# Two-layer RWKV, retention and gated-unit mixer with feed-forward network

A Trainium2 kernel in Tile, and a series of changes to it. Each change is traced through the code, then its result is given.

Each of the `L` layers projects its input, mixes it through RWKV, retention and gated-unit branches, merges the three and runs a feed-forward network. In `rwkv` a loop walks eight chunks of 64 tokens; four values of `m` and two of `h` name eight heads, each head on one half of the partitions. Per chunk, the sums in `Q[:, 1]` go to `xb`, products with the solved triangle in `GB` give `U`, and `U` completes the output sums in `P1` and the next state sums in `Qn`, from which VectorE updates `St`. These sums live in PSUM tiles of tag `sm`, one 2 KiB bank each. Tile supplies the waits between engines, `po` keeps chosen instructions in written order, and `fill` draws units of other projections from `self.filler` into the gaps.

## The inputs

The reference program's inputs, by name, type and shape:

~~~text
x: float32 [1, 512, 1024]
norm1_g: float32 [2, 1024]
w_in: float32 [2, 1024, 7424]
rw_mu: float32 [2, 1792]
rw_w0: float32 [2, 512]
rw_w_up: float32 [2, 64, 512]
rw_a0: float32 [2, 512]
rw_a_up: float32 [2, 64, 512]
rw_g_up: float32 [2, 128, 512]
rw_k_k: float32 [2, 512]
rw_k_a: float32 [2, 512]
rw_r_k: float32 [2, 8, 64]
rw_lnx_g: float32 [2, 8, 64]
rw_lnx_b: float32 [2, 8, 64]
sg_ln_g: float32 [2, 512]
sg_ln_b: float32 [2, 512]
sg_w_s: float32 [2, 4, 128, 128]
sg_b: float32 [2, 4, 128]
w_branch: float32 [2, 3, 512, 1024]
w_out: float32 [2, 1024, 1024]
norm2_g: float32 [2, 1024]
ffn_w_up: float32 [2, 1024, 5632]
ffn_conv_w: float32 [2, 3, 5632]
ffn_conv_b: float32 [2, 5632]
ffn_w_down: float32 [2, 2816, 1024]
final_g: float32 [1024]
~~~

## The kernel

This version passes the check below. Parts that the changes do not touch are left out, as marked.

~~~python
import math
from contextlib import ExitStack, nullcontext, suppress
import numpy as np
import concourse.bass as bass
from concourse import mybir
F32 = mybir.dt.float32
F32R = mybir.dt.float32r
AF = mybir.ActivationFunctionType
ALU = mybir.AluOpType
AX = mybir.AxisListType
ADD, SUB, MUL, POW, MAX = ALU.add, ALU.subtract, ALU.mult, ALU.pow, ALU.max
L = 2
D = 1024
S = 512
NC = 4
NFF = 22
DFF = 2816
RWC, RETC, SGC = 1792, 1536, 1024
NU, NR, NFP = 31, 16, 39
FIRST = (12, 4, 0, 8)
FILL = (36, 2, 1)
KEPT = 6
PRE = {(0, "f", 2): 0, (0, "f", 4): 1, (0, "f", 6): 2, (0, "f", 8): 3, (0, "d", 0): 4, (0, "d", 1): 5, (0, "d", 2): 6, (0, "d", 3): 7,
       (0, "d", 4): 8, (0, "d", 5): 9, (0, "d", 6): 10}
SEQ = "0 H 0 S 0 U S U S 0 S 0 0 S 2 2 Y 0 0 2 1 2 1 2 1 2 1 2 1 2 1 1 1"
NRAW = 3
AHEAD = {None: 2, "p": 4, "r": 3, "f": 3, "u": 5, "q": 4}
DEEP = 6
EXP_HALF = math.exp(-0.5)
PC = {}
# ... lines 31 to 35 left out
NPC = _o
CC = {}
# ... lines 38 to 41 left out
NCC = _o
class Emit:
    def __init__(self, ctx, tc, a, plan=None):
# ... lines 45 to 48 left out
        tp = lambda n, b, **k: ctx.enter_context(tc.tile_pool(name=n, bufs=b, **k))
# ... lines 50 to 58 left out
    def nm(self, s):
        self.cnt += 1
        return f"{s}_{self.cnt}"
    def u(self, shape=(128, 512), dt=F32, n="u"):
        return self.up.tile(list(shape), dt, name=self.nm(n), tag="u")
    def acc(self, shape=(128, 512)):
        return self.pa.tile(list(shape), F32, name=self.nm("acc"), tag="acc")
    def sm(self, shape=(128, 512)):
        return self.ps.tile(list(shape), F32, name=self.nm("sm"), tag="sm")
    def small(self, shape, n="s", bufs=None):
        kw = {} if bufs is None else {"bufs": bufs}
        return self.sp.tile(list(shape), F32, name=self.nm(n), tag=n, **kw)
    def rw(self, shape, n, bufs):
        return self.rwp.tile(list(shape), F32, name=self.nm(n), tag=n, bufs=bufs)
    def r(self, shape=(128, 512), dt=F32, n="r"):
        return self.rg.tile(list(shape), dt, name=self.nm(n), tag="r")
# ... lines 75 to 94 left out
    def kept(self, i):
        if self.keep:
            self.tc.keep_in_program_order(i)
    def load(self, u, queue=None):
        name, l, i, c0, n, _ = u
        raw = self.u(n="wr") if u[5] in ("q", "u") and self.nraw % 2 else self.wp.tile([128, 512], F32, name=self.nm("wr"), tag="wr", bufs=NRAW)
        src = self.tsum[i] if name == "tsum" else self.a[name][l, i]
        with self.tc.high_priority():
            self.kept((queue or self.nc.sync).dma_start(raw[:, :n], src[:, c0:c0 + n]))
        self.raws.append(raw)
        self.nraw += 1
    def part(self, u):
        raw, n, pool = self.raws.pop(0), u[4], u[5]
        self.turn = (self.turn + 1) % 5 if pool in ("p", "q") else 4
        if pool is None or self.turn < 3:
            hi, lo = [self.wp.tile([128, 512], F32R, name=self.nm(t), tag=t, bufs=3) for t in ("wh", "wl")]
        else:
            hi, lo = [{"f": self.f, "r": self.r, "u": self.u, "p": self.u, "q": self.u}[pool](dt=F32R, n=t) for t in ("sh", "sl")]
        with self.tc.high_priority() if pool in (None, "p", "q") else nullcontext():
            self.kept(self.nc.scalar.copy(hi[:, :n], raw[:, :n]))
            self.kept(self.nc.vector.tensor_tensor(lo[:, :n], raw[:, :n], hi[:, :n], op=SUB))
        self.parts.append((hi, lo))
        self.npart += 1
    def split(self, src, al=None):
        al = al or self.u
        hi, lo = al(dt=F32R, n="hi"), al(dt=F32R, n="lo")
        self.nc.scalar.copy(hi, src)
        self.nc.vector.tensor_tensor(lo, src, hi, op=SUB)
        return hi, lo
    def mm3(self, ps, w, x, start, stop, **kw):
        (wh, wl), (xh, xl) = w, x
        def mm(*x, **y):
            i = self.nc.tensor.matmul(*x, **y, **kw)
            if self.pin:
                self.tc.keep_in_program_order(i)
        mm(ps, wh, xl, start=start, stop=False)
        mm(ps, wh, xh, start=False, stop=False)
        mm(ps, wl, xh, start=False, stop=stop)
    def matF(self, ps, w, xs):
        for _ in self.matFg(ps, w, xs):
            pass
    def matFg(self, ps, w, xs):
        K = len(xs)
        for k0 in range(0, K, 4):
            nk = min(4, K - k0)
            hi, lo = self.unit(*w[:3], w[3] + k0 * 128, nk * 128)
            for j in range(nk):
                k = k0 + j
                sl = slice(j * 128, j * 128 + 128)
                self.mm3(ps, (hi[:, sl], lo[:, sl]), xs[k], k == 0, k == K - 1)
            yield
    def colF(self, l, idx):
        ps = self.acc()
        self.matF(ps, ("wall", l, idx, 0), self.h)
        return ps
    def supK(self, l, idx):
        pss = [self.acc() for _ in range(NC)]
        for k in range(8):
            w = self.unit("wall", l, idx + k // 2, k % 2 * 512)
            xh, xl = self.h[k]
            for c in range(NC):
                cs = slice(c * 128, c * 128 + 128)
                self.mm3(pss[c], (xh[:, cs], xl[:, cs]), w, k == 0, k == 7)
            if k < 7:
                yield
        return pss
    def supT(self, l, idx):
        w = []
        for cs in ((0, 1), (2, 3)):
            pss = [self.acc() for _ in cs]
            for k in range(8):
# ... lines 166 to 168 left out
                for ps, c in zip(pss, cs):
                    self.mm3(ps, (xh[:, c * 128:c * 128 + 128], xl[:, c * 128:c * 128 + 128]), w[k], k == 0, k == 7)
                if cs[0] and k in (2, 5):
                    yield None, None
            for c in cs:
                yield c, pss[c % 2]
    def norm_z(self, st, xj, gname):
        g = self.p(gname, len(st["z"]))
        hi, lo = self.u(dt=F32R, n="hi"), self.u(dt=F32R, n="lo")
        if self.keep and not st["z"]:
            self.kept(self.nc.vector.tensor_scalar(hi, xj, g, None, op0=MUL))
        else:
            self.kept(self.nc.scalar.activation(hi, xj, AF.Copy, scale=g))
        self.kept(self.nc.vector.scalar_tensor_tensor(lo, xj, g, hi, op0=MUL, op1=SUB))
        st["z"].append((hi, lo))
    def norm_sq(self, st, xj):
        sq = self.u(n="sq")
        self.kept(self.nc.scalar.activation(sq, xj, AF.Square))
        if st["acc"] is not None:
            self.kept(self.nc.vector.tensor_tensor(sq, st["acc"], sq, op=ADD))
        st["acc"] = sq
    def turned(self, o, T, t, q):
        self.nc.vector.transpose(T.rearrange("p (f j d) -> p j f d", j=4, d=32), t.rearrange("p (j f d) -> p j f d", j=4, d=32))
        d = self.trip(T, q)
        for f in range(4):
            q.dma_start(o[32 * f:32 * f + 32, :].rearrange("d (a x) -> d a x", a=4), d[:, f * 128:f * 128 + 128].rearrange("(a d) x -> d a x", d=32))
    def trip(self, t, q):
        d = self.dp.tile([128, 512], F32, name=self.nm("tr"))
        q.dma_start(d, t)
        return d
    def presum(self, l, stage, m):
        if self.pre:
            q, b = self.pre.pop()
            V = self.nc.vector
# ... lines 203 to 206 left out
            for p, t in zip((7, 5, 6, 4), (b[3], b[1], b[0], b[2])):
                self.tsum[q, p] = self.dp.tile([128, 512], F32, name=self.nm("ts"))
                self.nc.gpsimd.dma_start(self.tsum[q, p], t)
        q = PRE.get((l, stage, m))
        if q is not None:
            b = self.fpre.pop(0) if stage == "f" else [self.u(n="pre") for _ in range(4)]
            for i, t in enumerate(b):
                self.nc.gpsimd.dma_start(t, self.a["wdt"][0, 2 * q + i // 2][:, i % 2 * 512:i % 2 * 512 + 512])
            self.pre.append((q, b))
    def norm_new(self):
        return {"z": [], "acc": None}
    def norm_stats(self, st):
        nc = self.nc
        pt = self.sm((128, 4))
        for c in range(NC):
            self.tc.keep_in_program_order(nc.tensor.matmul(pt[:, c:c + 1], st["acc"][:, c * 128:c * 128 + 128], self.c("ones")[:, 0:1], start=True, stop=True))
        ms = self.small((128, 4), "ms")
        nc.vector.tensor_scalar(ms, pt, 1.0 / D, 1e-6, op0=MUL, op1=ADD)
        self.rsT = self.small((128, 4), "rs")
        nc.gpsimd.tensor_tensor(self.rsT, ms, self.c("mhalf")[:, 0:4], op=POW)
    def norm_rows(self):
        pb = self.sm()
        for c in range(NC):
            self.tc.keep_in_program_order(self.nc.tensor.transpose(pb[:, c * 128:c * 128 + 128], self.rsT[:, c:c + 1].to_broadcast([128, 128]), self.c("ident")))
        self.rsF = self.small((128, 512), "rsF", bufs=1)
        self.nc.scalar.copy(self.rsF, pb)
    def norm_bcast(self, st, cols):
        nc, po = self.nc, self.tc.keep_in_program_order
        hi, lo = st["sq"]
        pb = self.sm()
        po(nc.tensor.matmul(pb, self.ones, lo, start=True, stop=False))
        po(nc.tensor.matmul(pb, self.ones, hi, start=False, stop=True))
# ... lines 239 to 241 left out
        for c in range(NC):
            cs = slice(c * 128, c * 128 + 128)
            nc.vector.reciprocal(self.rsF[:, cs], rms[:, cs])
        if cols:
# ... lines 246 to 250 left out
    def firstK(self, st):
        self.h, self.pin = st["z"], True
        pss = [self.acc() for _ in FIRST]
        for k in range(8):
            if k == 6:
                self.norm_stats(st)
            elif k == 7:
                self.norm_rows()
            hi, lo = self.unit("wk0", 0, k, 0)
            cs = [slice(i * 128, i * 128 + 128) for i in range(NC)]
            if k == 0:
                for w, x in ((hi, 0), (hi, 1), (lo, 0)):
                    for ps, s in zip(pss, cs):
                        self.tc.keep_in_program_order(self.nc.tensor.matmul(ps, w[:, s], self.h[0][x], start=w is hi and x == 0, stop=False))
                continue
            for ps, s in zip(pss, cs):
# ... lines 267 to 269 left out
    def firstF(self, l, ids, st, at):
        self.h = st["z"]
        pss = [self.acc() for _ in ids]
        gs = [self.matFg(ps, ("wall", l, i, 0), self.h) for ps, i in zip(pss, ids)]
        self.pin = True
        for i, g in enumerate(gs + gs):
            if i == at:
                self.norm_bcast(st, l and ids[0] == 12)
            next(g)
        self.pin = False
        return pss
    def c(self, n):
        i = list(CC).index(n)
        end = list(CC.values())[i + 1] if i + 1 < len(CC) else NCC
        return self.con[:, CC[n]:end]
    def p(self, n, j):
        return self.pc[:, PC[n] + j:PC[n] + j + 1]
    def run(self):
        nc, tc, a, V = self.nc, self.tc, self.a, self.nc.vector
        self.con = self.cp.tile([128, NCC], F32, name="con")
        self.pre, self.tsum = [], {}
        self.rst = self.cp.tile([128, 512], F32, name="rst")
        self.bonesR = self.cp.tile([128, 128], F32R, name="bonesR")
        self.ones = self.cp.tile([128, 128], F32R, name="ones")
# ... lines 294 to 298 left out
        first = tc.tile_pool(name="x0", bufs=1)
        x0 = first.__enter__().tile([128, 520], F32, name="x0g", tag="x0g")
# ... lines 301 to 303 left out
        with tc.high_priority():
            for j in range(8):
                q, o, i = (nc.scalar, xs[j], a["xT"][:, j, :]) if j in (1, 3) else (nc.sync, xs[j], a["xT"][:, j, :])
                tc.keep_in_program_order(q.dma_start(*((o, i) if j else (x0, a["x0g"]))))
                if self.plan and j in (0, 1, 2):
                    self.load(self.plan[self.nraw], nc.sync if j else nc.scalar)
        tc.keep_in_program_order(nc.scalar.copy(self.small((128, 1), "ms"), self.rst[:, 0:1]))
        tc.keep_in_program_order(nc.scalar.copy(self.ones, self.rst[:, 0:128]))
        for step in "z0 w z1 w z2 w z3 s0 s1 w z4 s2 z5 s3 w c z6 s4 w z7 s5 s6 s7 w w".split():
            if step == "w":
                if self.plan:
                    if self.nraw == self.npart:
                        self.load(self.plan[self.nraw])
                    self.part(self.plan[self.npart])
            elif step == "c":
                g1 = self.pc
                self.load_pc(0)
                tc.keep_in_program_order(nc.scalar.dma_start(self.con, a["con"]))
                self.pc, g1 = g1, self.pc
            elif step[0] == "z":
                self.norm_z(st, xs[int(step[1])], "n1")
            else:
# ... lines 326 to 343 left out
    def load_pc(self, l):
        self.pc = self.sp.tile([128, NPC], F32, name=self.nm("pc"), tag="pc")
        self.tc.keep_in_program_order(self.nc.scalar.dma_start(self.pc, self.a["pcols"][l]))
    def mixer(self, l, nst):
        self.pool = None
        with self.tc.tile_pool(name=f"rw{l}", bufs=1) as rp:
# ... lines 350 to 354 left out
        self.rp = self.tc.tile_pool(name=f"ff{l}", bufs=NFP)
# ... lines 356 to 375 left out
        for step in SEQ.split():
            if step == "S":
                ysg += self.ret_row(*next(rows))
            elif step == "H":
                self.ret_heads()
            elif step == "U":
                next(rest), next(rest)
            elif step == "Y":
                yret = self.ret_out()
            elif step == "0":
                mg.append(self.merge(l, 0, len(mg), yrw))
            elif step == "2":
                mg[m2] = self.merge(l, 2, m2, ysg, mg[m2])
                m2 += 1
# ... lines 390 to 392 left out
    def fillers(self, l):
        yield from self.gates(l)
        yield from self.ret_proj(l)
        self.ug = []
        yield from self.sgu_u(l, range(2))
    def gates(self, l):
        self.gd = {}
        for br in range(3):
            for m in range(8):
# ... lines 402 to 409 left out
                d = self.dp.tile([128, 512], F32, name=self.nm("gd"))
                self.nc.scalar.dma_start(d, t)
                self.gd[br, m] = d
                yield
    def fill(self, n, pin=False):
        self.pin = pin
        for _ in range(n):
            next(self.filler, None)
        self.pin = False
    def f(self, shape=(128, 512), dt=F32, n="a"):
        return self.fp.tile(list(shape), dt, name=self.nm(n), tag="a")
    def rwkv(self, l, nst):
        nc, V, A, a = self.nc, self.nc.vector, self.nc.scalar, self.a
        T, P = nc.tensor, nc.gpsimd
# ... lines 424 to 438 left out
        for i in range(2):
            wua, s = self.u(n="wua"), self.u(dt=F32R, n="wus")
            self.tc.keep_in_program_order(nc.scalar.dma_start(wua, a["wua"][l, i]))
            A.copy(s, wua)
            Ws.append((wua, s))
        ready = dict(zip(FIRST, self.firstF(l, FIRST[:3], nst, 3) if l else self.firstK(nst)))
# ... lines 445 to 447 left out
        def col(m):
            ps = ready.pop(m) if m in ready else self.colF(l, m)
            p = self.r(n="rwp")
            V.tensor_tensor(p, ps, self.rsF, op=MUL)
            t = self.r(n="rwc")
            A.activation(t, p, AF.Identity, scale=omu[:, m:m + 1])
            V.scalar_tensor_tensor(t[:, 1:], p[:, :511], self.p("mu", m), t[:, 1:], op0=MUL, op1=ADD)
            return t
        wa = col(12)
        Xs = []
        for i in range(2):
# ... lines 459 to 465 left out
            hi, lo = self.u(dt=F32R, n="hi"), self.u(dt=F32R, n="lo")
            A.copy(hi, x)
            P.tensor_tensor(lo, x, hi, op=SUB)
            Xs.append((hi, lo))
        GB = self.rwp.tile([128, 32, 128], F32, name=self.nm("GB"))
        F = self.rwp.tile([128, 4, 8], F32, name=self.nm("F"))
        xb, U, St = [self.rwp.tile([128, 4, 64], F32, name=self.nm(n)) for n in ("XB", "U", "S")]
        hv, po = [slice(0, 64), slice(64, 128)], self.tc.keep_in_program_order
        X, Y, BK, Vf, bv = [], [], [], [], []
        kc, rc = [], []
        def cols3(m):
            kc.append(col(4 + m))
            rc.append(col(m))
            Vf.append(col(8 + m))
        def prep(m):
            k, r, v = kc[m], rc[m], Vf[m]
            ms = slice(m * 128, m * 128 + 128)
            pL, pA = self.sm(), self.sm()
            for o, w, (xh, xl) in zip((pL, pA), Ws, Xs):
                T.matmul(o, w[:, ms], xl, start=True, stop=False)
                T.matmul(o, w[:, ms], xh, start=False, stop=True)
            x, y = [self.rw((128, 8, 128), n, 4) for n in ("X", "Y")]
            bk = self.rw((128, 8, 2, 64), "bk", 4)
# ... lines 489 to 517 left out
            for g in range(2):
                pB, pK = [self.sm((128, 4, 128)) for _ in range(2)]
                for j in range(4):
                    c = 4 * g + j
                    for h in range(2):
                        i = T.matmul(pK[hv[1 - h], j, :], bk[hv[h], c, 1, :], x[hv[h], c, :], start=True, stop=True)
                        if c or h:
                            po(i)
                        po(T.matmul(pB[hv[h], j, :], bk[hv[h], c, 0, :], x[hv[h], c, :], start=True, stop=True))
                A.copy(GB[:, 8 * m + 4 * g:8 * m + 4 * g + 4, :], pB)
                A.copy(y[:, 4 * g:4 * g + 4, :], pK)
            for h in range(2):
                yr, gr = y[hv[h]].rearrange("p c (a t) -> p c a t", a=2), GB[hv[h], 8 * m:8 * m + 8, 64:128]
                P.affine_select(yr, yr, [[0, 8], [1, 2], [1, 64]], ALU.is_ge, 0.0, base=-1, channel_multiplier=-1)
                P.affine_select(gr, gr, [[0, 8], [1, 64]], ALU.is_ge, 0.0, base=0, channel_multiplier=-1)
            X.append(x); Y.append(y); BK.append(bk)
        def bonus(m):
            kp, r, v = kc[m], rc[m], Vf[m]
            V.scalar_tensor_tensor(kp, r, self.p("rk", m), kp, op0=MUL, op1=MUL)
            kh, kl = self.split(kp, self.r)
            pbn = self.sm()
            po(T.matmul(pbn, self.bonesR, kl, start=True, stop=False))
            po(T.matmul(pbn, self.bonesR, kh, start=False, stop=True))
            V.tensor_tensor(kp, v, pbn, op=MUL)
            bv.append(kp)
        if l == 0:
            self.tc.keep_in_program_order(V.memset(self.rst[:, 0:512:64], 0.0))
            self.tc.keep_in_program_order(A.copy(self.bonesR, self.c("bones")))
        cols3(0)
        if l:
# ... lines 548 to 559 left out
        prep(3)
        bonus(3)
        A.activation(gd, gd, AF.Tanh, scale=0.5)
        V.tensor_scalar(gd, gd, 0.5, 0.5, op0=MUL, op1=ADD)
        def turn(o, d, head):
            n = o.shape[1] // 2
            for h in range(2):
                for j in range(2):
                    r = 64 * head(h) + 32 * j
                    nc.sync.dma_start(o[r:r + 32, :].rearrange("d (e x) -> d e x", e=2), d[hv[h], j * n:j * n + n].rearrange("(e d) x -> d e x", d=32))
        def vturn(m):
            t, o = self.r(n="vT"), self.r(n="Vt")
            V.transpose(t.rearrange("p (j c d) -> p c j d", j=2, d=32), Vf[m].rearrange("p (c j d) -> p c j d", j=2, d=32))
            turn(o, self.trip(t, nc.sync), lambda h: 1 - h)
            Vf[m] = o
        def bturn(m, g):
            t, o = self.r(n="bkT"), self.r(n="bkS")
            V.transpose(t.rearrange("p (q c d) -> p c q d", c=4, d=32), BK[m][:, 4 * g:4 * g + 4].rearrange("p c a (e d) -> p c (a e) d", d=32))
            d = self.trip(t, nc.sync)
            for a in range(2):
                turn(o[:, 256 * a:256 * a + 256], d[:, 256 * a:256 * a + 256], lambda h: h ^ a)
            back.append((BK[m][:, 4 * g:4 * g + 4].rearrange("p c a (e d) -> p a c e d", d=32), o.rearrange("p (a e c d) -> p a c e d", a=2, e=2, d=32)))
        back = []
        vop = lambda R, m, c: Vf[m][R].rearrange("p (e c d) -> p e c d", e=2, d=32)[:, :, c, :]
        for m in range(4):
            vturn(m)
        for b in range(4):
            q, R, O = b % 2, slice(32 * b, 32 * b + 32), slice(32 * (b ^ 1), 32 * (b ^ 1) + 32)
            A.copy(sw[R], pr[O, :, q::2])
            V.tensor_tensor(n2[R], pr[R, :, q::2], sw[R], op=ADD)
        n2 = n2.rearrange("p m c -> p (m c)")
        V.tensor_scalar(n2, n2, 1e-24, None, op0=MAX)
        V.reciprocal(n2, n2)
        self.pool = None
        def turns():
            for m in range(4):
                bturn(m, 0)
        self.solve(GB, n2, turns)
        yT, mh = [], [(m, h) for m in range(4) for h in range(2)]
        def mm(o, l, r, start=False):
            po(T.matmul(o, l, r, start=start, stop=True, skip_group_check=True))
        while back:
            po(A.copy(*back.pop(0)))
        self.fill(1, True)
        self.fill(FILL[2], True)
        def inner(c, Qn, Pn, S=None, Q=None, P1=None):
            for m, h in mh:
                if S is not None:
                    mm(Q[hv[h], 1, m, :], X[m][hv[h], c - 1, 0:64], S[hv[h], m, :])
                if Qn is not None:
                    mm(Qn[hv[h], 1, m, :], Y[m][hv[1 - h], c, 0:64], vop(hv[1 - h], m, c), m == 0)
            if Q is not None:
                turnX(Q)
            for m, h in mh:
                if S is not None:
                    mm(P1[hv[1 - h], 0, m, :], X[m][hv[h], c - 1, 64:128], S[hv[h], m, :])
                if Pn is not None:
                    mm(Pn[hv[1 - h], 0, m, :], Y[m][hv[1 - h], c, 64:128], vop(hv[1 - h], m, c), m == 0)
        def turnX(Q):
            po(V.tensor_copy(xb[:, 0:2], Q[:, 1, 0:2]))
            po(A.copy(xb[:, 2:4], Q[:, 1, 2:4]))
        def banks():
            return self.sm((128, 2, 4, 64)), self.sm((128, 1, 4, 64))
        Q, P1 = banks()
        inner(0, Q, P1)
        turnX(Q)
        for c in range(8):
            if c % 2 == 0:
                y = self.r(n="y")
            self.fill((2 if c else 1) * FILL[2], True)
            for i in range(2):
                if back and c > 1:
                    po(A.copy(*back.pop(0)))
                if c < 2:
                    bturn(2 * c + i, 1)
            Qn, Pn = banks() if c < 7 else (None, None)
            inner(c + 1, Qn, Pn, *((St, Q, P1) if c else ()))
            for m, h in mh:
                if c < 7:
                    mm(Qn[hv[h], 0, m, :], BK[m][hv[1 - h], c, 1, :], vop(hv[1 - h], m, c))
                mm(Q[hv[h], 0, m, :], GB[hv[h], 8 * m + c, 0:64], xb[hv[h], m, :], m == 0)
            po(A.copy(U, Q[:, 0]))
            self.fill(FILL[2], True)
            for m, h in mh:
                mm(P1[hv[1 - h], 0, m, :], GB[hv[h], 8 * m + c, 64:128], U[hv[h], m, :])
                if c < 7:
                    mm(Qn[hv[h], 0, m, :], BK[m][hv[h], c, 0, :], U[hv[h], m, :])
            Q = Qn
            if c < 7:
                f = F[:, :, c:c + 1].to_broadcast([128, 4, 64])
                if c == 0:
                    V.tensor_tensor(St, Q[:, 0], f, op=MUL)
                else:
                    V.tensor_tensor(St, St, Q[:, 0], op=ADD)
                    po(V.tensor_tensor(St, St, f, op=MUL))
            py, P1 = P1[:, 0], Pn
            yr = hv[c % 2]
            for h in range(2):
                A.copy(y[yr].rearrange("p (m h d) -> p m h d", h=2, d=64)[:, :, h, :], py[hv[1 - h]])
            if c % 2 == 0:
                continue
            h8 = lambda t: t.rearrange("p (h d) -> p h d", d=64)
            s1 = self.small((128, 8), "s1")
            V.tensor_reduce(s1, h8(y), axis=AX.X, op=ADD)
            V.tensor_scalar(s1, s1, 1.0 / 64, None, op0=MUL)
            V.tensor_tensor(h8(y), h8(y), s1.unsqueeze(2).to_broadcast([128, 8, 64]), op=SUB)
            sq = self.r(n="ysq")
            A.activation(sq, y, AF.Square)
            s2 = self.small((128, 8), "s2")
            V.tensor_reduce(s2, h8(sq), axis=AX.X, op=ADD)
            V.tensor_scalar(s2, s2, 1.0 / 64, 64e-5, op0=MUL, op1=ADD)
            rs = self.small((128, 8), "rs8")
            nc.gpsimd.tensor_tensor(rs, s2, self.c("mhalf")[:, 0:8], op=POW)
            V.tensor_tensor(h8(y), h8(y), rs.unsqueeze(2).to_broadcast([128, 8, 64]), op=MUL)
            o = self.r(n="yF")
            self.turned(o, self.r(n="yt"), y, nc.sync)
            yT.append(o)
        return yT, bv, gd
    def rwkv_out(self, l, yT, bv, gd):
        nc, V, A, T, a = self.nc, self.nc.vector, self.nc.scalar, self.nc.tensor, self.a
        gw, gx = self.split(self.gup, self.f), self.split(gd, self.f)
        self.yrw = []
        for m in range(4):
            ms = slice(m * 128, m * 128 + 128)
            t = self.f(n="yF")
            for c in range(NC):
                q = lambda x: x.rearrange("p (a d) -> p a d", d=32)
                A.activation(q(t[:, 128 * c:128 * c + 128]), yT[c].rearrange("p (a j d) -> p a j d", j=4, d=32)[:, :, m, :], AF.Identity, scale=self.p("lg", m), bias=self.p("lb", m))
            V.tensor_tensor(t, t, bv[m], op=ADD)
            pg = self.sm()
            self.mm3(pg, (gw[0][:, ms], gw[1][:, ms]), gx, True, True)
            V.tensor_tensor(t, t, pg, op=MUL)
            self.yrw.append(self.split(t, self.f))
            yield
    def solve(self, G, n2, then):
        V, A, T = self.nc.vector, self.nc.scalar, self.nc.tensor
        flat = lambda t: t.rearrange("p t s -> p (t s)")
        po = self.tc.keep_in_program_order
        grp = [slice(32 * i, 32 * i + 32) for i in range(4)]
        def diag(d):
            for i, R in enumerate(grp):
                g = G[R, :, 32 * (i % 2):32 * (i % 2) + 32]
                o, s = (d[R], g) if d is GD else (g, d[R])
                if i < 2:
                    A.copy(o, s)
                else:
                    self.nc.gpsimd.tensor_copy(o, s)
        GD = self.rw((128, 32, 32), "cs", 3)
# ... lines 708 to 710 left out
        NS = self.rw((128, 32, 32), "cs", 3)
        TS = self.rw((128, 32, 32), "cs", 3)
        TMP = self.rwp.tile([128, 288], F32, name=self.nm("TMP"))
# ... lines 714 to 726 left out
        TD = self.rw((128, 32, 32), "cs", 3)
        for e in (slice(0, 16), slice(16, 32)):
            V.transpose(TD[:, :, e].rearrange("p u s -> p s u"), TS[:, :, e].rearrange("p t s -> p s t"))
        then()
        lo = [slice(64 * h, 64 * h + 32) for h in range(2)]
        hi = [slice(64 * h + 32, 64 * h + 64) for h in range(2)]
        self.fill(FILL[0] - 1)
        TT = self.rw((128, 32, 32), "cs", 3)
        for e in (slice(0, 16), slice(16, 32)):
            po(V.transpose(TT[:, :, e].rearrange("p u t -> p t u"), TS[:, e]))
        diag(TT)
        self.fill(1)
        zs = [self.r((128, 16, 32), n="zs") for _ in range(2)]
        z = [[self.sm((128, 16, 32)) for _ in range(2)] for _ in range(2)]
        for g, i in [(g, i) for g in range(2) for i in range(16)]:
            for h in range(2):
                po(T.matmul(z[g][h][(hi, lo)[i % 2][h], i, :], G[lo[h], 16 * g + i, 32:64], TD[lo[h], 16 * g + i, :], start=True, stop=True))
        for g in range(2):
            for h in range(2):
                for e in range(2):
                    (V.tensor_copy if h else A.copy)(zs[g][hi[h], e::2], z[g][h][(hi, lo)[e][h], e::2])
        self.fill(FILL[1], True)
        pt = [[self.sm((128, 16, 32)) for _ in range(2)] for _ in range(2)]
        for g, i in [(g, i) for g in range(2) for i in range(16)]:
            for h in range(2):
                po(T.matmul(pt[g][h][(lo, hi)[i % 2][h], i, :], zs[g][hi[h], i, :], TT[hi[h], 16 * g + i, :], start=True, stop=True))
        for g in range(2):
            for h in range(2):
                for e in range(2):
                    (V.tensor_copy if h else A.copy)(G[lo[h], 16 * g + e:16 * g + 16:2, 32:64], pt[g][h][(lo, hi)[e][h], e::2])
    def ret_proj(self, l):
        nc, V, A, a = self.nc, self.nc.vector, self.nc.scalar, self.a
# ... lines 759 to 794 left out
    def tabs(self, l, c):
        t = [self.u((128, 2, 256), n="tab") for _ in range(2)]
        for i in range(2):
            self.nc.gpsimd.dma_start(t[i], self.a["rot"][:, i, c:c + 2, :])
        return t
# ... lines 800 to 817 left out
    def ret_heads(self):
        A, V = self.nc.scalar, self.nc.vector
        self.qF, self.kF = [], []
        for c in range(NC):
            t = self.r((128, 4, 4, 32), n="qF")
            A.copy(t, self.qk[c].rearrange("p (a j d) -> p j a d", j=4, d=32))
            t = t.rearrange("p j a d -> p j (a d)")
            self.qF.append(t[:, 0:2])
# ... lines 826 to 833 left out
    def ret_row(self, read, score, gates=()):
        nc, V, A, T, po = self.nc, self.nc.vector, self.nc.scalar, self.nc.tensor, self.tc.keep_in_program_order
        hv = [slice(0, 64), slice(64, 128)]
        out = [self.sgu_out(g) for g in gates]
        R, X, hd = self.R, [self.sm((128, 4, 128)) for _ in range(2)], [(j, h) for j in range(2) for h in range(2)]
        new = [True, True]
        def mm(h, i, lhsT, rhs, stop=True):
            po(T.matmul(X[h][:, i, :], lhsT, rhs, start=new[h], stop=stop, skip_group_check=True))
            new[h] = False
        if read is not None:
            v, g = self.vt[read], self.yg[read]
            for j, h in hd:
                i = 2 * j + h
                mm(h, j, self.sc[:, j, h, :], v[:, 128 * i:128 * i + 128], read == 0)
            for j, h in hd if read else ():
                mm(h, j, self.qF[read][hv[h], j, :], self.Rc[hv[h], j, :])
        if score is not None:
            for j, h in hd:
                mm(h, 2 + j, self.kF[score][hv[h], j, :], self.qF[score][hv[h], j, :])
        if read is not None:
            y = self.u((128, 2, 2, 128), n="ry")
            for h in range(2):
                A.copy(y[:, :, h, :], X[h][:, 0:2, :])
        if score is not None:
            sc = self.u((128, 2, 2, 128), n="sc")
            rm = self.c("rmask").rearrange("p (j h i) -> p j h i", h=2, i=128)
# ... lines 860 to 862 left out
            if score < NC - 1:
                kd, v = self.kd.pop(0), self.vt[score]
                pk = self.sm((128, 2, 128))
                for j, h in hd:
                    i = 2 * j + h
                    po(T.matmul(pk[hv[h], j, :], kd[:, i, :], v[:, 128 * i:128 * i + 128], start=j == 0, stop=True, skip_group_check=True))
                Rn = self.small((128, 2, 128), "R")
                for j in range(2):
# ... lines 871 to 874 left out
                self.R = Rn
        if read is not None:
            y = y.rearrange("p j h e -> p (j h) e")
            sq = self.u((128, 4, 128), n="rsq")
# ... lines 879 to 888 left out
    def ret_out(self):
        out = []
        for h in range(4):
            pt = self.sm()
            for c in range(NC):
                self.tc.keep_in_program_order(self.nc.tensor.transpose(pt[:, c * 128:c * 128 + 128], self.yg[c][:, h * 128:h * 128 + 128], self.c("ident")))
            out.append(self.split(pt, self.f))
        return out
    def sgu_v(self, l):
        nc, V, A, a = self.nc, self.nc.vector, self.nc.scalar, self.a
        self.vg = []
        for c, ps in self.supT(l, 30):
            if ps is None:
                yield
                continue
# ... lines 904 to 916 left out
    def sgu_u(self, l, gs):
        for g in gs:
            pu = self.acc()
            f = self.matFg(pu, ("wall", l, 26 + g, 0), self.h)
            next(f)
            yield
            next(f)
            ug = self.u(n="sgu")
            self.nc.vector.tensor_tensor(ug, pu, self.rsF, op=MUL)
            self.nc.scalar.activation(ug, ug, AF.Gelu)
            self.ug.append(ug)
            yield
    def sgu_bias(self):
        nc, V = self.nc, self.nc.vector
        bs = self.bs
        pb = self.sm((128, 4, 128))
        for i in (1, 0):
            nc.tensor.matmul(pb, self.ones, self.wsp[i], start=i == 1, stop=i == 0)
        for g in range(4):
            V.scalar_tensor_tensor(bs[:, g, :], pb[:, g, :], self.p("sb", g), bs[:, g, :], op0=MUL, op1=ADD)
    def sgu_out(self, g):
        V, T = self.nc.vector, self.nc.tensor
        pm = self.sm((128, 4, 128))
        for c in range(NC):
            self.tc.keep_in_program_order(T.matmul(pm[:, c, :], self.vg[c][:, g * 128:g * 128 + 128], self.ws[:, g, :], start=True, stop=True))
        t = self.u((128, 4, 128), n="sgm")
        V.scalar_tensor_tensor(t, pm, self.p("sg", g), self.bs[:, g, :].unsqueeze(1).to_broadcast([128, 4, 128]), op0=MUL, op1=ADD)
        t2 = t.rearrange("p c i -> p (c i)")
        V.tensor_tensor(t2, t2, self.ug[g], op=MUL)
        return self.split(t2, self.f)
    def merge(self, l, br, m, y, sum=None, add=None):
        nc = self.nc
        t = self.f(n="gth")
        nc.gpsimd.dma_start(t, self.gd[br, m])
        ps = self.acc()
        self.matF(ps, ("wall", l, 58 + br * 4 + m // 2, m % 2 * 512), y)
        nc.vector.scalar_tensor_tensor(t, t, 1.0, ps, op0=ADD, op1=MUL)
        if sum is None:
            return t
        (add or nc.gpsimd).tensor_tensor(sum, sum, t, op=ADD)
        return sum
# ... lines 958 to 970 left out
    def ffn_up(self, l, st, x):
# ... lines 972 to 974 left out
        def at(**kw):
            nt[0] += 1
            return (self.f if nt[0] <= NFP else self.r)(dt=F32R, n="ah")
# ... lines 978 to 981 left out
        for i in range(NFF):
            if l == 0 and i % 2 == 0 and 2 <= i <= 10:
                self.presum(l, "f", i)
            if x and i % 2 == 1 and i < 17:
                o = self.r(n="xt")
                self.turned(o, self.r(n="xT"), x[i // 2], nc.gpsimd)
                self.xt.append(o.rearrange("p (a c d) -> p c a d", c=4, d=32))
            cs = []
            self.keep = l == L - 1 and i > 1
            for j in (i, NFF + i):
                ps = first.pop(0) if first else self.colF(l, 78 + 2 * i + (j >= NFF))
# ... lines 993 to 1006 left out
            if l < L - 1:
                act.append(self.split(th, at))
            elif i % 2 == 0:
                even = th
            else:
# ... lines 1012 to 1016 left out
    def halves(self, a, b, q, at):
        V, P, h = self.nc.vector, self.nc.gpsimd, [slice(0, 256), slice(256, 512)]
        s, d = [self.wp.tile([128, 512], F32, name=self.nm(t), tag=t, bufs=3) for t in ("wh", "wl")]
        ab = self.dp.tile([128, 512], F32, name=self.nm("ab"))
        if q % 2 == 0:
            self.s4 = self.dp.tile([128, 512], F32, name=self.nm("s4"))
# ... lines 1023 to 1030 left out
    def ffn_down(self, l, act, x, st):
# ... lines 1032 to 1034 left out
        for m in range(8):
# ... lines 1036 to 1040 left out
            d = self.dp.tile([128, 512], F32, name=self.nm("xd"))
# ... lines 1042 to 1045 left out
    def last(self, act):
        nc, V, A, P, po = self.nc, self.nc.vector, self.nc.scalar, self.nc.gpsimd, self.tc.keep_in_program_order
        Q, H = NFF // 2, [slice(0, 512), slice(512, 1024)]
# ... lines 1049 to 1051 left out
        def unit(p, q):
            if p > 3:
                return self.unit("tsum", 0, (q, p), 0)
            return self.unit("wdt", 0, 2 * q + (p > 1), 512 * (p == 3))
        def prod(ps, x, at, r, w, first, end, **kw):
            cs = slice(at + 128 * r, at + 128 * r + 128)
            self.mm3(ps, (x[0][:, cs], x[1][:, cs]), w, first, end, **kw)
        def fetch(src, n):
            o = self.u(n="sp")
            po(nc.sync.dma_start(o[:, :n], src[:, :n]))
            return o, n
        def both(o, n):
            hi, lo = self.f(dt=F32R, n="hi"), self.f(dt=F32R, n="lo")
            po(A.copy(hi[:, :n], o[:, :n]))
            po(V.tensor_tensor(lo[:, :n], o[:, :n], hi[:, :n], op=SUB))
            return hi, lo
        def side(i):
            if i % 4 == 1 and i // 4 < Q:
                raws.append(fetch(act[i // 4][2], 512))
            if i % 8 == 3 and i // 8 < 5:
                raws.append(fetch(act[i // 4 + 1][3], 512))
            if i == 42:
                raws.append(fetch(act[Q - 1][3], 256))
            if i >= 8 and i % 4 == 0:
                ab.append(both(*raws.pop(0)))
            if i >= 10 and i % 8 == 2 and len(s4) < 5:
                s4.append(both(*raws.pop(0)))
        def half(ps):
            t = self.u(n="e")
            po(A.activation(t, ps, AF.Copy, scale=0.5))
            return t
        def addx(ps, h, c):
            y = self.r(n="v")
            for j in range(4):
                v = lambda t: t[:, 128 * j:128 * j + 128].rearrange("p (a d) -> p a d", d=32)
                x = self.xt[4 * h + j][:, c]
                V.scalar_tensor_tensor(v(y), v(ps), 0.5, x, op0=MUL, op1=ADD)
            return y
        def plus(y, ps, z):
            return V.scalar_tensor_tensor(y, ps, 0.5, z, op0=MUL, op1=ADD)
        def square(y, s):
            return A.activation(self.u(n="sq")[:, 0:y.shape[1]], y, AF.Square, accum_out=s)
        def factor(s, b):
            rs = self.small((128, 1), "frs", 4)
            po(A.activation(rs, s, AF.Sqrt, scale=1.0 / D, bias=b))
            po(V.reciprocal(rs, rs))
            return rs
        pss = {p: [(self.acc if p in (7, 5) else self.sm)() for _ in range(2)] for p in (7, 5, 6, 4)}
        self.pool, ab, s4, e1, f0, raws, n = "q", [], [], [], [], [], 0
        for q in range(Q):
            self.keep = q > 1
            s, t = act[q][:2]
            for p in (7, 5, 6, 4) if q < Q - 1 else (6, 7, 5, 4):
# ... lines 1105 to 1108 left out
                for r in range(2):
                    prod(pss[p][r], x, at, r, w, q == 0, q == Q - 1)
                if q == Q - 1 and p in (6, 7):
                    for r in range(2):
                        (e1 if p == 6 else f0).append(half(pss[p][r]))
# ... lines 1114 to 1118 left out
        def go3(q, r, i, w):
            h, (x, at) = parts[r][i], (s4[q // 2], q % 2 * 256 + 128 * r)
            ps = out3[r][i][:, 0:h.stop - h.start]
            self.mm3(ps, (x[0][:, at:at + 128], x[1][:, at:at + 128]), (w[0][:, h], w[1][:, h]), q == 0, q == Q - 1)
            return ps
        def go(p, q, r, w):
            if p == 3:
                for i in range(r + 1):
                    go3(q, r, i, w)
                return
            prod(out[p][r], ab[q], 256 * (p - 1), r, w, q == 0 and p > 1, q == Q - 1, skip_group_check=p == 1)
# ... lines 1130 to 1212 left out
_INV_FREQ = [float.fromhex(s) for s in (
# ... lines 1214 to 1246 left out
def _chunks(w):
    K, N = w.shape
    return w.reshape(K // 128, 128, N // 128, 128).transpose(2, 1, 0, 3).reshape(N // 128, 128, K)
def _tblock(w):
    return w.reshape(4, 2, 128, 512).transpose(0, 2, 1, 3).reshape(4, 128, 1024)
def _cols(v):
    return v.reshape(-1, 128).T
# ... lines 1254 to 1289 left out
def kernel(**inputs):
# ... lines 1291 to 1295 left out
    for last in (False, True):
        nc = _bacc.Bacc("TRN2", target_bir_lowering=False, num_devices=1)
        args = {n: nc.dram_tensor(n, v.shape, F32, kind="ExternalInput").ap() for n, v in arrays.items()}
        args["out"] = nc.dram_tensor("out", (NC, 128, D), F32, kind="ExternalOutput").ap()
# ... lines 1300 to 1309 left out
~~~

## The check

Each version is built for the chip and then run in the instruction-level simulator with its race detector on. The run must end, and the outputs must be finite and agree with the reference within bounds. A version can fail by a data race (a PSUM bank conflict among them), a semaphore race, a deadlock, NaN or inf, wrong values, a read of memory that it has not written, or a refusal by the build. The simulator fills memory that was never written with NaN and refuses most reads of bytes that still belong to an earlier tile. Tile gives a tile its slot at its first write; tiles of one tag take their slots in the order in which the code first writes them, while other ready work may be reordered; a deadlock over slots is found when the kernel is built.

## Change 1, to the kernel above

~~~diff
--- before.py
+++ after.py
@@ -602,49 +602,43 @@
             po(A.copy(*back.pop(0)))
         self.fill(1, True)
         self.fill(FILL[2], True)
-        def inner(c, Qn, Pn, S=None, Q=None, P1=None):
-            for m, h in mh:
-                if S is not None:
-                    mm(Q[hv[h], 1, m, :], X[m][hv[h], c - 1, 0:64], S[hv[h], m, :])
-                if Qn is not None:
-                    mm(Qn[hv[h], 1, m, :], Y[m][hv[1 - h], c, 0:64], vop(hv[1 - h], m, c), m == 0)
-            if Q is not None:
-                turnX(Q)
-            for m, h in mh:
-                if S is not None:
-                    mm(P1[hv[1 - h], 0, m, :], X[m][hv[h], c - 1, 64:128], S[hv[h], m, :])
-                if Pn is not None:
-                    mm(Pn[hv[1 - h], 0, m, :], Y[m][hv[1 - h], c, 64:128], vop(hv[1 - h], m, c), m == 0)
-        def turnX(Q):
-            po(V.tensor_copy(xb[:, 0:2], Q[:, 1, 0:2]))
-            po(A.copy(xb[:, 2:4], Q[:, 1, 2:4]))
-        def banks():
-            return self.sm((128, 2, 4, 64)), self.sm((128, 1, 4, 64))
-        Q, P1 = banks()
-        inner(0, Q, P1)
-        turnX(Q)
+        Q = self.sm((128, 2, 4, 64))
+        for m, h in mh:
+            mm(Q[hv[h], 1, m, :], Y[m][hv[1 - h], 0, 0:64], vop(hv[1 - h], m, 0), m == 0)
         for c in range(8):
             if c % 2 == 0:
                 y = self.r(n="y")
-            self.fill((2 if c else 1) * FILL[2], True)
+            if c:
+                self.fill(FILL[2], True)
             for i in range(2):
                 if back and c > 1:
                     po(A.copy(*back.pop(0)))
                 if c < 2:
                     bturn(2 * c + i, 1)
-            Qn, Pn = banks() if c < 7 else (None, None)
-            inner(c + 1, Qn, Pn, *((St, Q, P1) if c else ()))
-            for m, h in mh:
-                if c < 7:
-                    mm(Qn[hv[h], 0, m, :], BK[m][hv[1 - h], c, 1, :], vop(hv[1 - h], m, c))
-                mm(Q[hv[h], 0, m, :], GB[hv[h], 8 * m + c, 0:64], xb[hv[h], m, :], m == 0)
-            po(A.copy(U, Q[:, 0]))
+            P1 = self.sm((128, 2, 4, 64))
+            for m, h in mh if c else ():
+                mm(P1[hv[1 - h], 0, m, :], X[m][hv[h], c, 64:128], St[hv[h], m, :], m == 0)
+                mm(Q[hv[h], 1, m, :], X[m][hv[h], c, 0:64], St[hv[h], m, :])
+            V.tensor_copy(xb, Q[:, 1])
+            self.fill(FILL[2], True)
+            Q = self.sm((128, 2, 4, 64)) if c < 7 else None
+            for i in (0, 4, 5, 6, 7, 1, 2, 3):
+                for h in range(2):
+                    m, o = i % 4, 1 - h
+                    if c < 7 and i < 4:
+                        mm(Q[hv[h], 0, m, :], BK[m][hv[o], c, 1, :], vop(hv[o], m, c), m == 0)
+                    elif c < 7:
+                        mm(Q[hv[h], 1, m, :], Y[m][hv[o], c + 1, 0:64], vop(hv[o], m, c + 1))
+                    if i < 4:
+                        mm(P1[hv[h], 1, m, :], GB[hv[h], 8 * m + c, 0:64], xb[hv[h], m, :], c == m == 0)
+                    else:
+                        mm(P1[hv[o], 0, m, :], Y[m][hv[o], c, 64:128], vop(hv[o], m, c))
+            A.copy(U, P1[:, 1])
             self.fill(FILL[2], True)
             for m, h in mh:
                 mm(P1[hv[1 - h], 0, m, :], GB[hv[h], 8 * m + c, 64:128], U[hv[h], m, :])
                 if c < 7:
-                    mm(Qn[hv[h], 0, m, :], BK[m][hv[h], c, 0, :], U[hv[h], m, :])
-            Q = Qn
+                    mm(Q[hv[h], 0, m, :], BK[m][hv[h], c, 0, :], U[hv[h], m, :])
             if c < 7:
                 f = F[:, :, c:c + 1].to_broadcast([128, 4, 64])
                 if c == 0:
@@ -652,7 +646,7 @@
                 else:
                     V.tensor_tensor(St, St, Q[:, 0], op=ADD)
                     po(V.tensor_tensor(St, St, f, op=MUL))
-            py, P1 = P1[:, 0], Pn
+            py = P1[:, 0]
             yr = hv[c % 2]
             for h in range(2):
                 A.copy(y[yr].rearrange("p (m h d) -> p m h d", h=2, d=64)[:, :, h, :], py[hv[1 - h]])
~~~

The chunk loop is rewritten: `inner`, `turnX` and `banks` go, `P1` also takes the sums copied to `U`, and the copies into `xb` and `U` lose `po`. Two things are to be checked: whether each partition half of `Q` and `P1` gets its start flag before any sum it must keep, and whether `P1` and `Q` can take their `sm` slots in the written order without deadlock.

For c ≥ 1 the first writes to `P1` are the `X` products, flagged by `m == 0` once per half; the `GB` and `Y` products follow unflagged. For c = 0 the list `(0, 4, 5, 6, 7, 1, 2, 3)` puts i = 0 first, and its two `GB` products carry `c == m == 0`, one per half. The new `Q` is flagged at i = 0 alone. Every flag thus precedes all kept sums of its half. Where a half's row tile changes, PE first waits for `xb` or `U`, copied after the last earlier product, as the Trainium skill's page "PSUM — Partial Sum Buffer" requires. Without `po`, those copies stay ordered by the data they read and feed.

The kernel writes `Qn` and `Pn` while `Q` and `P1` are still needed, so `sm` has at least four slots. Now at most four overlap: the previous `P1`, the old `Q`, `P1` and the new `Q`. The first two are freed by the copies into `y` and `xb`, both fed by earlier matmuls. At most two tiles must outlast any `fill`, against three before. The claims succeed in written order.

Verdict: it passes the check.

Result: the version passed the check.

## Change 2, on top of change 1

~~~diff
--- before.py
+++ after.py
@@ -605,40 +605,51 @@
         Q = self.sm((128, 2, 4, 64))
         for m, h in mh:
             mm(Q[hv[h], 1, m, :], Y[m][hv[1 - h], 0, 0:64], vop(hv[1 - h], m, 0), m == 0)
+        pairs = [slice(0, 2), slice(2, 4)]
+        def inner(c, P1, Qn, ms):
+            for m, h in mh[2 * ms.start:2 * ms.stop]:
+                o = 1 - h
+                if c < 7:
+                    mm(Qn[hv[h], 1, m, :], Y[m][hv[o], c + 1, 0:64], vop(hv[o], m, c + 1), m == 0)
+                mm(P1[hv[o], 0, m, :], Y[m][hv[o], c, 64:128], vop(hv[o], m, c), c == m == 0)
+        def middle(c, P1, Qn, ms):
+            for m, h in mh[2 * ms.start:2 * ms.stop]:
+                o = 1 - h
+                if c < 7:
+                    mm(Qn[hv[h], 0, m, :], BK[m][hv[o], c, 1, :], vop(hv[o], m, c))
+                mm(P1[hv[h], 1, m, :], GB[hv[h], 8 * m + c, 0:64], xb[hv[h], m, :])
+            po(A.copy(U[:, ms], P1[:, 1, ms]))
+        def outer(c, P1, Qn, ms):
+            for m, h in mh[2 * ms.start:2 * ms.stop]:
+                mm(P1[hv[1 - h], 0, m, :], GB[hv[h], 8 * m + c, 64:128], U[hv[h], m, :])
+                if c < 7:
+                    mm(Qn[hv[h], 0, m, :], BK[m][hv[h], c, 0, :], U[hv[h], m, :])
         for c in range(8):
             if c % 2 == 0:
                 y = self.r(n="y")
             if c:
-                self.fill(FILL[2], True)
+                self.fill(2 * FILL[2], True)
             for i in range(2):
                 if back and c > 1:
                     po(A.copy(*back.pop(0)))
                 if c < 2:
                     bturn(2 * c + i, 1)
             P1 = self.sm((128, 2, 4, 64))
-            for m, h in mh if c else ():
-                mm(P1[hv[1 - h], 0, m, :], X[m][hv[h], c, 64:128], St[hv[h], m, :], m == 0)
-                mm(Q[hv[h], 1, m, :], X[m][hv[h], c, 0:64], St[hv[h], m, :])
-            V.tensor_copy(xb, Q[:, 1])
+            for ms in pairs:
+                for m, h in mh[2 * ms.start:2 * ms.stop] if c else ():
+                    mm(P1[hv[1 - h], 0, m, :], X[m][hv[h], c, 64:128], St[hv[h], m, :], m == 0)
+                    mm(Q[hv[h], 1, m, :], X[m][hv[h], c, 0:64], St[hv[h], m, :])
+                po(V.tensor_copy(xb[:, ms], Q[:, 1, ms]))
+            if c == 0:
+                self.fill(FILL[2], True)
+            Qn = self.sm((128, 2, 4, 64)) if c < 7 else None
+            for part in (inner, middle):
+                for ms in pairs:
+                    part(c, P1, Qn, ms)
             self.fill(FILL[2], True)
-            Q = self.sm((128, 2, 4, 64)) if c < 7 else None
-            for i in (0, 4, 5, 6, 7, 1, 2, 3):
-                for h in range(2):
-                    m, o = i % 4, 1 - h
-                    if c < 7 and i < 4:
-                        mm(Q[hv[h], 0, m, :], BK[m][hv[o], c, 1, :], vop(hv[o], m, c), m == 0)
-                    elif c < 7:
-                        mm(Q[hv[h], 1, m, :], Y[m][hv[o], c + 1, 0:64], vop(hv[o], m, c + 1))
-                    if i < 4:
-                        mm(P1[hv[h], 1, m, :], GB[hv[h], 8 * m + c, 0:64], xb[hv[h], m, :], c == m == 0)
-                    else:
-                        mm(P1[hv[o], 0, m, :], Y[m][hv[o], c, 64:128], vop(hv[o], m, c))
-            A.copy(U, P1[:, 1])
-            self.fill(FILL[2], True)
-            for m, h in mh:
-                mm(P1[hv[1 - h], 0, m, :], GB[hv[h], 8 * m + c, 64:128], U[hv[h], m, :])
-                if c < 7:
-                    mm(Q[hv[h], 0, m, :], BK[m][hv[h], c, 0, :], U[hv[h], m, :])
+            for ms in pairs:
+                outer(c, P1, Qn, ms)
+            Q = Qn
             if c < 7:
                 f = F[:, :, c:c + 1].to_broadcast([128, 4, 64])
                 if c == 0:
~~~

The chunk loop's matmuls and its copies into `xb` and `U` are split into the two slices of `pairs`, with new `inner`, `middle` and `outer` functions, and the `fill` calls move. Two things are to be checked: whether every start flag in `P1` and `Qn` precedes all sums kept in that bank and partition half, and whether each pair's copy into `xb` or `U` reads finished sums before its matmuls use it.

At c = 0 there is no `X` product, so `inner` writes `P1` first, flagged by `c == m == 0` in each half; for c ≥ 1 the `X` products carry the flag at m = 0. `Qn` is flagged at m = 0 in `inner`, and `middle` flags nothing. Every flag precedes the sums kept. Each `xb[:, ms]` copy follows its pair's `X` products, each `U[:, ms]` copy its pair's `GB` products, and their users come later.

What breaks is `P1` between these stages, at c = 1. `X` products take stationary rows `hv[h]` to `P1[hv[1 - h], 0, m, :]`; `inner` takes rows `hv[o]` to `P1[hv[o], 0, m, :]`. Partitions 64-127 receive row tile 0 (m = 3, h = 0), then row tile 64 (m = 0, h = 0). The second pair's `Q` products wait for the first `xb` copy, which read that bank, so PE has seen only the first pair finish. `inner` uses `Y` and `Vf` and waits for neither copy. The Trainium skill's page "PSUM — Partial Sum Buffer" says different row tiles may not write one bank and quadrant together: a data race, harmful on the chip too.

Verdict: it fails with a data race.

Result: the version failed with a data race.

~~~text
PsumBankConflict: PSUM bank conflict (core 0): PE WRITE(sm_511_2566) and the earlier PE WRITE(sm_511_2566) both use PSUM bank 7, partitions 64-95, and nothing orders them: the earlier instruction is PE instruction #1226 and engine PE is only synchronized with PE instructions through #1221. PSUM collision: two Tensor Engine matmuls from different row tiles (stationary operands at SBUF partitions 0 and 64, tiling mode 64x64) write the same PSUM bank quadrant (partitions 64-127 and 64-127) without ordering. The PE array runs different row tiles of one tiling mode concurrently; on trn2 this is NRT error 1004 (PSUM_COLLISION) at 4 or more fp32 columns per matmul and silently wrong sums at 1-2 columns. Order the two with a semaphore wait, or put them on different banks. (neuron-cc's scheduler fences such pairs, in a pass concourse does not run; Tile serializes the accesses to each PSUM bank.)
[cut]
~~~

## Change 3, to the kernel above

~~~diff
--- before.py
+++ after.py
@@ -652,7 +652,7 @@
                 else:
                     V.tensor_tensor(St, St, Q[:, 0], op=ADD)
                     po(V.tensor_tensor(St, St, f, op=MUL))
-            py, P1 = P1[:, 0], Pn
+            py = P1[:, 0]
             yr = hv[c % 2]
             for h in range(2):
                 A.copy(y[yr].rearrange("p (m h d) -> p m h d", h=2, d=64)[:, :, h, :], py[hv[1 - h]])
~~~

The statement that set `py` and also rebound `P1` to `Pn` at the end of each chunk now sets only `py`. Two things are to be checked: whether `P1` in each iteration names the tile that `inner` filled with that chunk's `Y` products, and whether the `A.copy` into `y` reads sums of that chunk alone.

Before the loop, `Q, P1 = banks()` and `inner(0, Q, P1)` place chunk 0's `Y` products in `P1`. In iteration c, `inner(c + 1, Qn, Pn, *((St, Q, P1) if c else ()))` places the next chunk's `Y` products in `Pn`. `Q = Qn` still moves on, but with `py = P1[:, 0]` alone nothing reads `Pn` again: seven such tiles, c = 0 to 6, are written and dropped. From c = 1 on, `P1` names the first tile and lacks that chunk's `Y` products.

At c = 1 that tile receives `X[m][hv[h], c - 1, 64:128]` times `St` inside `inner(2, ...)`, then `GB` times `U`. Both calls leave `start=False`, and the `m == 0` flags for `Pn` clear another bank, so both add onto chunk 0's finished sums. The `A.copy` into `y` reads chunk 0's output plus two of chunk 1's three terms; by c = 7 the tile mixes eight chunks.

All bytes read were written, and `P1`, `Q`, `Qn` and `Pn` still number four, so it builds and runs. Subtracting the mean and scaling `y` cannot remove foreign sums: `yT` carries wrong values.

Verdict: it gives wrong values.

Result: the version gave wrong values.

~~~text
output 0 (1, 512, 1024): relative error 8.273e-01 (under 2e-2 is asked for); farthest at (0, 114, 440): -1.5056287050247192 for 3.5127289295196533
~~~

## Change 4, on top of change 1

~~~diff
--- before.py
+++ after.py
@@ -605,40 +605,50 @@
         Q = self.sm((128, 2, 4, 64))
         for m, h in mh:
             mm(Q[hv[h], 1, m, :], Y[m][hv[1 - h], 0, 0:64], vop(hv[1 - h], m, 0), m == 0)
+        pairs = [slice(0, 2), slice(2, 4)]
+        def inner(c, P1, Qn, ms):
+            for m, h in mh[2 * ms.start:2 * ms.stop]:
+                o = 1 - h
+                if c < 7:
+                    mm(Qn[hv[h], 1, m, :], Y[m][hv[o], c + 1, 0:64], vop(hv[o], m, c + 1), m == 0)
+                mm(P1[hv[o], 0, m, :], Y[m][hv[o], c, 64:128], vop(hv[o], m, c), c == m == 0)
+        def middle(c, P1, Qn, ms):
+            for m, h in mh[2 * ms.start:2 * ms.stop]:
+                o = 1 - h
+                if c < 7:
+                    mm(Qn[hv[h], 0, m, :], BK[m][hv[o], c, 1, :], vop(hv[o], m, c))
+                mm(P1[hv[h], 1, m, :], GB[hv[h], 8 * m + c, 0:64], xb[hv[h], m, :])
+            po(A.copy(U[:, ms], P1[:, 1, ms]))
+        def outer(c, P1, Qn, ms):
+            for m, h in mh[2 * ms.start:2 * ms.stop]:
+                mm(P1[hv[1 - h], 0, m, :], GB[hv[h], 8 * m + c, 64:128], U[hv[h], m, :])
+                if c < 7:
+                    mm(Qn[hv[h], 0, m, :], BK[m][hv[h], c, 0, :], U[hv[h], m, :])
         for c in range(8):
             if c % 2 == 0:
                 y = self.r(n="y")
-            if c:
-                self.fill(FILL[2], True)
+            self.fill((2 if c else 1) * FILL[2], True)
             for i in range(2):
                 if back and c > 1:
                     po(A.copy(*back.pop(0)))
                 if c < 2:
                     bturn(2 * c + i, 1)
             P1 = self.sm((128, 2, 4, 64))
-            for m, h in mh if c else ():
-                mm(P1[hv[1 - h], 0, m, :], X[m][hv[h], c, 64:128], St[hv[h], m, :], m == 0)
-                mm(Q[hv[h], 1, m, :], X[m][hv[h], c, 0:64], St[hv[h], m, :])
-            V.tensor_copy(xb, Q[:, 1])
+            for ms in pairs:
+                for m, h in mh[2 * ms.start:2 * ms.stop] if c else ():
+                    mm(P1[hv[1 - h], 0, m, :], X[m][hv[h], c, 64:128], St[hv[h], m, :], m == 0)
+                    mm(Q[hv[h], 1, m, :], X[m][hv[h], c, 0:64], St[hv[h], m, :])
+                po(V.tensor_copy(xb[:, ms], Q[:, 1, ms]))
+            if c == 0:
+                self.fill(FILL[2], True)
+            Qn = self.sm((128, 2, 4, 64)) if c < 7 else None
+            for part in (inner, middle):
+                for ms in pairs:
+                    part(c, P1, Qn, ms)
             self.fill(FILL[2], True)
-            Q = self.sm((128, 2, 4, 64)) if c < 7 else None
-            for i in (0, 4, 5, 6, 7, 1, 2, 3):
-                for h in range(2):
-                    m, o = i % 4, 1 - h
-                    if c < 7 and i < 4:
-                        mm(Q[hv[h], 0, m, :], BK[m][hv[o], c, 1, :], vop(hv[o], m, c), m == 0)
-                    elif c < 7:
-                        mm(Q[hv[h], 1, m, :], Y[m][hv[o], c + 1, 0:64], vop(hv[o], m, c + 1))
-                    if i < 4:
-                        mm(P1[hv[h], 1, m, :], GB[hv[h], 8 * m + c, 0:64], xb[hv[h], m, :], c == m == 0)
-                    else:
-                        mm(P1[hv[o], 0, m, :], Y[m][hv[o], c, 64:128], vop(hv[o], m, c))
-            A.copy(U, P1[:, 1])
-            self.fill(FILL[2], True)
-            for m, h in mh:
-                mm(P1[hv[1 - h], 0, m, :], GB[hv[h], 8 * m + c, 64:128], U[hv[h], m, :])
-                if c < 7:
-                    mm(Q[hv[h], 0, m, :], BK[m][hv[h], c, 0, :], U[hv[h], m, :])
+            for ms in pairs:
+                outer(c, P1, Qn, ms)
+            Q = Qn
             if c < 7:
                 f = F[:, :, c:c + 1].to_broadcast([128, 4, 64])
                 if c == 0:
~~~

The chunk loop is split into the two slices of `pairs`, with new `inner`, `middle` and `outer` functions, and the `fill` calls are placed and counted anew. Two things are to be checked: whether the units drawn from `self.filler`, over all `fill` calls, fit the slots and the order that later code relies on, and whether every start flag in `P1` and `Qn` precedes all sums kept in its bank and partition half.

At c = 0 the loop draws 1 + 1 + 1 units and at each later chunk 2 + 1, so 24 in all; the version it starts from draws 2 and then 3 each, 23. `fill` calls `next(self.filler, None)`, so the extra draw brings units forward in unchanged order and tolerates an empty generator. At that first draw only `Q` of the loop's `sm` tiles is held.

For c = 0, `inner` flags `P1` by `c == m == 0`; for c ≥ 1 the `X` products flag it at m = 0. `Qn` is flagged only in `inner`, before `middle`. The flags hold.

At c = 1 the row tiles collide in `P1`. The second pair's `X` product with m = 3, h = 0 goes from rows 0-63 to partitions 64-127; `inner` then sends `Y` rows 64-127 (m = 0, `o` = 1) there. No `fill` and no wait for that product lies between: `inner` does not read `xb`, and PE's wait for the first `xb` copy covers only the first pair. The Trainium skill's page "TensorE: Matmul & The Clock Gate" says row tiles run concurrently, so these two 64-column writes to one bank race, on the chip too.

Verdict: it fails with a data race.

Result: the version failed with a data race.

~~~text
PsumBankConflict: PSUM bank conflict (core 0): PE WRITE(sm_515_2585) and the earlier PE WRITE(sm_515_2585) both use PSUM bank 7, partitions 64-95, and nothing orders them: the earlier instruction is PE instruction #1238 and engine PE is only synchronized with PE instructions through #1233. PSUM collision: two Tensor Engine matmuls from different row tiles (stationary operands at SBUF partitions 0 and 64, tiling mode 64x64) write the same PSUM bank quadrant (partitions 64-127 and 64-127) without ordering. The PE array runs different row tiles of one tiling mode concurrently; on trn2 this is NRT error 1004 (PSUM_COLLISION) at 4 or more fp32 columns per matmul and silently wrong sums at 1-2 columns. Order the two with a semaphore wait, or put them on different banks. (neuron-cc's scheduler fences such pairs, in a pass concourse does not run; Tile serializes the accesses to each PSUM bank.)
[cut]
~~~
